# Head 0's value projection joins the interleaved opening key and query products, with the weight staging, PSUM tiles and deferred-work counts reworked to match

A Trainium2 kernel in Tile, reviewed for correctness before it was run.

## The reference

~~~python
import math
import jax, jax.numpy as jnp
from jax import lax
import numpy as np
D_MODEL = 2048
BATCH = 1
SEQ = 512
DEPTH = 1
N_META = 16
ATTN_WIDTH = D_MODEL // 2
CONV_WIDTH = D_MODEL - ATTN_WIDTH
HEAD_DIM = 128
N_ATTN_HEADS = ATTN_WIDTH // HEAD_DIM
CONV_K = 3
D_FF = -(-(8 * D_MODEL) // (3 * 256)) * 256
Q_BLOCK = 128
IN_COLS = 3 * ATTN_WIDTH + 3 * CONV_WIDTH
EPS = 1e-6
kernel_name = "hymba_stickbreak_shortconv_swiglu"
def _rmsnorm(x, g):
    xf = x.astype(jnp.float32)
    y = xf * lax.rsqrt(jnp.mean(xf * xf, axis=-1, keepdims=True) + EPS)
    return (y * g.astype(jnp.float32)).astype(x.dtype)
def _stick_breaking_block(q_blk, k_ctx, v_ctx, q_start):
    nq = q_blk.shape[1]
    nk = k_ctx.shape[1]
    z = jnp.einsum('bqhd,bkhd->bhqk', q_blk.astype(jnp.float32),
                   k_ctx.astype(jnp.float32)) / math.sqrt(HEAD_DIM)
    qpos = q_start + jnp.arange(nq)
    kpos = jnp.arange(nk)
    causal = kpos[None, :] < qpos[:, None]
    log_beta = jax.nn.log_sigmoid(z)
    log_keep = jnp.where(causal, jax.nn.log_sigmoid(-z), 0.0)
    log_pass = lax.cumsum(log_keep, axis=3, reverse=True) - log_keep
    w = jnp.where(causal, jnp.exp(log_beta + log_pass), 0.0)
    o = jnp.einsum('bhqk,bkhd->bqhd', w, v_ctx.astype(jnp.float32))
    return o.astype(q_blk.dtype)
def _stick_breaking_attention(q, k, v):
    bounds = [(0, N_META)] + [(N_META + i * Q_BLOCK, N_META + (i + 1) * Q_BLOCK)
                              for i in range(SEQ // Q_BLOCK)]
    outs = [_stick_breaking_block(q[:, s:e], k[:, :e], v[:, :e], s) for s, e in bounds]
    return jnp.concatenate(outs, axis=1)
def _causal_dwconv(u, w):
    rhs = w[:, None, :].astype(u.dtype)
    return lax.conv_general_dilated(
        u, rhs, window_strides=(1,), padding=[(CONV_K - 1, 0)],
        dimension_numbers=('NWC', 'WIO', 'NWC'), feature_group_count=u.shape[-1])
def setup_inputs(seed: int = 0) -> dict:
    key = jax.random.key(seed)
    ks = jax.random.split(key, 16)
    f32 = jnp.float32
    def gain(k, shape):
        return 1.0 + 0.02 * jax.random.normal(k, shape, f32)
    return {
        "x": jax.random.normal(ks[0], (BATCH, SEQ, D_MODEL), f32),
        "meta_tokens": jax.random.normal(ks[1], (N_META, D_MODEL), f32),
        "g_mix": gain(ks[2], (DEPTH, D_MODEL)),
        "w_in": jax.random.normal(ks[3], (DEPTH, D_MODEL, IN_COLS), f32) * D_MODEL ** -0.5,
        "g_q": gain(ks[4], (DEPTH, HEAD_DIM)),
        "g_k": gain(ks[5], (DEPTH, HEAD_DIM)),
        "conv_w": jax.random.normal(ks[6], (DEPTH, CONV_K, CONV_WIDTH), f32) * CONV_K ** -0.5,
        "g_attn_out": gain(ks[7], (DEPTH, ATTN_WIDTH)),
        "g_conv_out": gain(ks[8], (DEPTH, CONV_WIDTH)),
        "w_out": jax.random.normal(ks[9], (DEPTH, D_MODEL, D_MODEL), f32) * D_MODEL ** -0.5,
        "g_ffn": gain(ks[10], (DEPTH, D_MODEL)),
        "w_gate": jax.random.normal(ks[11], (DEPTH, D_MODEL, D_FF), f32) * D_MODEL ** -0.5,
        "w_up": jax.random.normal(ks[12], (DEPTH, D_MODEL, D_FF), f32) * D_MODEL ** -0.5,
        "w_down": jax.random.normal(ks[13], (DEPTH, D_FF, D_MODEL), f32) * D_FF ** -0.5,
    }
def reference(x, meta_tokens, g_mix, w_in, g_q, g_k, conv_w, g_attn_out, g_conv_out,
              w_out, g_ffn, w_gate, w_up, w_down):
    b = x.shape[0]
    meta = jnp.broadcast_to(meta_tokens.astype(x.dtype)[None], (b, N_META, D_MODEL))
    h = jnp.concatenate([meta, x], axis=1)
    L = h.shape[1]
    for l in range(DEPTH):
        n = _rmsnorm(h, g_mix[l])
        p = n @ w_in[l]
        q, k, v, gb, gc, u = jnp.split(
            p, np.cumsum([ATTN_WIDTH, ATTN_WIDTH, ATTN_WIDTH, CONV_WIDTH, CONV_WIDTH]), axis=-1)
        q = _rmsnorm(q.reshape(b, L, N_ATTN_HEADS, HEAD_DIM), g_q[l])
        k = _rmsnorm(k.reshape(b, L, N_ATTN_HEADS, HEAD_DIM), g_k[l])
        v = v.reshape(b, L, N_ATTN_HEADS, HEAD_DIM)
        o_attn = _stick_breaking_attention(q, k, v).reshape(b, L, ATTN_WIDTH)
        o_conv = gb * _causal_dwconv(gc * u, conv_w[l])
        o = jnp.concatenate([_rmsnorm(o_attn, g_attn_out[l]),
                             _rmsnorm(o_conv, g_conv_out[l])], axis=-1)
        h = h + o @ w_out[l]
        n2 = _rmsnorm(h, g_ffn[l])
        h = h + (jax.nn.silu(n2 @ w_gate[l]) * (n2 @ w_up[l])) @ w_down[l]
    return h[:, N_META:]
_drawn_inputs = setup_inputs
def setup_inputs(seed=0):
    import zlib
    import numpy as np
    out = dict(_drawn_inputs(seed))
    spreads = {}
    factors = {'g_q': 8.0, 'g_k': 8.0, 'g_attn_out': 5.297, 'g_conv_out': 5.618, 'g_ffn': 5.113}
    for name, (base, spread) in spreads.items():
        noise = np.random.default_rng([zlib.crc32(name.encode()), seed]).standard_normal(out[name].shape)
        drawn = base * np.exp(spread * noise) if base else spread * noise
        out[name] = __import__('jax').numpy.asarray(drawn.astype(out[name].dtype))
    for name, factor in factors.items():
        out[name] = (out[name] * factor).astype(out[name].dtype)
    return out
~~~

## The kernel before

This version passed the check below.

Parts that the change does not touch are left out, as marked.

~~~python
import math
from contextlib import ExitStack, nullcontext
import concourse.bass as bass
import concourse.tile as tile
from concourse import mybir
from concourse.masks import make_identity
from concourse._compat import with_exitstack
F32 = mybir.dt.float32
F32R = mybir.dt.float32r
AF = mybir.ActivationFunctionType
ALU = mybir.AluOpType
PSUM = bass.MemoryType.PSUM
P = 128
D = 2048
SEQ = 512
META = 16
L = META + SEQ
HEADS = 8
FF = 5632
KT = D // P
FT = FF // P
CHUNKS = (4, 6, 6, 6)
T2 = SEQ // 2
EPS = 1e-6
Q0 = [0, 112, 240, 368, 496]
@with_exitstack
def hybrid_layer(ctx: ExitStack, tc: tile.TileContext, xT, w_in, w_out, w_gu, w_down, vecs, out):
    nc = tc.nc
    ve, sc, gp, pe = nc.vector, nc.scalar, nc.gpsimd, nc.tensor
    def open_pool(name, bufs=1, **kw):
        return tc.alloc_tile_pool(name=name, bufs=bufs, reuse_waits="tile", **kw)
    keep = ctx.enter_context(tc.tile_pool(name="keep", bufs=1))
# ... lines 33 to 37 left out
    tmp = open_pool("tmp", side="right")
    pp = open_pool("pp", 2, space=PSUM)
    sm = open_pool("sm", 4, space=PSUM)
    n_tmp = [0]
    def t512(cols=SEQ, tag="t", bufs=6):
        n_tmp[0] += 1
        return tmp.tile([P, cols], F32, tag=tag, bufs=bufs, name=f"tmp{n_tmp[0]}")
    def small(name):
        return sm.tile([P, 512], F32, tag="sm", name=name)
    vec = keep.tile([P, 75], F32, name="vec")
# ... lines 48 to 50 left out
    g_att, g_cnv = vec[:, 32:40], vec[:, 40:48]
    g_q, g_k = vec[:, 48:49], vec[:, 49:50]
    cw = vec[:, 50:74]
    ones = const.tile([P, P], F32, name="ones")
    ve.memset(ones, 1.0)
    one = const.tile([P, 1], F32, name="one")
    ve.memset(one, 1.0)
    warm = small("warm")
    for i in range(10):
        pe.matmul(warm[:, :P], ones, ones, start=True, stop=True)
    ident = const.tile([P, P], F32, name="ident")
    make_identity(nc, ident)
    later = const.tile([P, P], F32, name="later")
# ... lines 64 to 67 left out
    carry = const.tile([P, P], F32R, name="carry")
    ve.tensor_copy(carry, later)
    ve.tensor_copy(carry[0:1, :], ones[0:1, :])
    ones_r = keep.tile([P, P], F32R, name="ones_r")
    ve.tensor_copy(ones_r, ones)
    later_r = const.tile([P, P], F32R, name="later_r")
    ve.tensor_copy(later_r, later)
    gq_s = const.tile([P, 1], F32, name="gq_s")
    ve.tensor_scalar(gq_s, g_q, 1.0 / math.sqrt(P), None, ALU.mult)
    acc_h = hpool.tile([P, SEQ], F32, name="acc_h")
    hpool.tile([P, 24], F32, name="pad_h")
    sw_in = sw.tile([P, 6 * 8 * P], F32, name="sw_in")
    sw_split = sw.tile([P, 6 * 8 * P], F32R, name="sw_split")
    def w_place(t, n, i):
        return t[:, i * n * P : (i + 1) * n * P]
    FIRST = ((0, 2), (2, 4), (4, 8), (8, 12), (12, 16))
    CB = 2
    OUT_TILES = [k + 8 * half for k in range(8) for half in (1, 0)]
    groups_w = [
        [w_in[c, b] for c in (16, *(c + j for j in range(1, HEADS) for c in (8, 0, 16)), 32, 40, *range(24, 24 + CB)) for b in range(2)],
        [w_out[OUT_TILES[2 * i + t], b] for i in range(KT // 2) for t, b in (((0, 0), (1, 0), (0, 1), (1, 1)) if not i else ((0, 0), (0, 1), (1, 0), (1, 1)))],
    ]
    assert all(len(g) % 4 == 0 for g in groups_w)
    pairs = []
    for j in range(1, HEADS):
        pairs.append((8, [w_in[c + j, b] for b in range(2) for c in (32, 40)]))
        if j >= CB and j % 2:
            pairs.append((8, [w_in[c, b] for b in range(2) for c in (23 + j, 24 + j)]))
    CONV = len(pairs)
    def gate_up(f):
        return 8, [w_gu[n, f, k] for k in range(2) for n in range(2)]
    def two_down(j, n):
        return 2 * n, [
            w_down[4 * j + m : 4 * j + m + 3 : 2, k, :, : n * P].rearrange("t p c -> p t c") for k in range(2) for m in range(2)
        ]
    for f in range(FT):
        pairs.append(gate_up(f))
    k0 = CHUNKS[0]
    for j in range(KT // 4):
        pairs.append(two_down(j, k0))
    for n in CHUNKS[1:]:
        for j in range(KT // 2):
            pairs.append((n, [w_down[2 * j + m, k][:, k0 * P : (k0 + n) * P] for k in range(2) for m in range(2)]))
        k0 += n
    QUADS = ("11", "12", "22", "21")
    SIX = CONV + FT + KT // 4
    pieces = [("first", a, b) for a, b in FIRST for _ in range(2)]
    n_first = len(pieces)
    pieces += [("wide", 0, i) for i in range(len(groups_w[0]))]
    pieces += [("pair", i, s) for i in range(CONV) for s in range(7)]
    pieces += [("wide", 1, i) for i in range(len(groups_w[1]))]
    pieces += [("pair", i, s) for i in range(CONV, len(pairs)) for s in range(7)]
    quads, sums, split_w, used, wide, raws = {}, {}, [], [0], {}, []
    S_AHEAD = 2
    READ_FIRST = (*range(CONV + 9, CONV + 13), *range(CONV + FT, SIX))
    latest, opened, cast, put_off = [None], [None], [None], []
    def load_first(i):
        _, a, b = pieces[i]
        at = w_place(sw_in, 8, 2 + (i + 1) % 2 * 2 + a // 8)
        raws.append(at[:, a % 8 * P : (a % 8 + b - a) * P])
        src = w_in[i % 2 * -8 + 8, a // 8][:, a % 8 * P : (a % 8 + b - a) * P]
        tc.keep_in_program_order(nc.sync.dma_start(raws[i], src))
    def quad_place(i, q):
        m = QUADS.index(q)
        return w_place(sw_in, pairs[i][0], m if i < SIX else (4 * (i - SIX) + m) % 6)
    def load_quad(i, q):
        if i < len(pairs):
            n, srcs = pairs[i]
            quads[i, q] = quad_place(i, q)
            src, dst = srcs[("11", "12", "21", "22").index(q)], quads[i, q]
            if len(src.shape) == 3:
                dst = dst.rearrange("p (t c) -> p t c", t=2)
            nc.sync.dma_start(dst, src)
    def load_wide(g, i):
        if i < len(groups_w[g]):
            wide[g, i] = w_place(sw_in, 8, i % 4)
            return nc.sync.dma_start(wide[g, i], groups_w[g][i])
        load_quad((0, CONV)[g], QUADS[i % 4])
    def load_next(i, q):
        m = QUADS.index(q)
        if i == CONV - 1:
            load_wide(1, m)
        elif i < SIX:
            load_quad(i + 1, q)
            if i + 1 == SIX and m == 3:
                load_quad(SIX + 1, QUADS[0])
        else:
            load_quad(i + 1 + (m + 2) // 4, QUADS[(m + 2) % 4])
    def split_quad(src, n, half=None, later=False):
        if half is None:
            at = (len(split_w) + 1) % (S_AHEAD + 1) * 16 * P
            hi, lo = (sw_split[:, at + i * n * P : at + (i + 1) * n * P] for i in range(2))
        else:
            at = half * 8 * P
            hi, lo = (sw_split[:, at + i * 4 * P : at + (i * 4 + n) * P] for i in range(2))
        cast[0] = sc.copy(hi, src)
        def low():
            latest[0] = ve.tensor_tensor(lo, src, hi.bitcast(F32), ALU.subtract)
        if not later:
            low()
        split_w.append((hi, lo))
        return low
    def add_quads(i, name, a, b):
        n = pairs[i][0]
        sums[name] = w_place(sw_in, n, (4 if n == 8 else 6) + ((name == "t3") ^ i % 2))
        return ve.tensor_tensor(sums[name], a, b, ALU.add)
    def add_t3(i, b):
        t3 = add_quads(i, "t3", b["12"], b["22"])
        if i == CONV + 1:
            tc.keep_in_program_order(t3)
        load_next(i, "12")
    def add_last(i, b):
        ve.tensor_tensor(sums["t2"], sums["t2"], b["21"], ALU.add)
        load_next(i, "21")
    FIRST_ORDER = (5, 0, 1, 2, 3, 4, 6)
    def read_first(i):
        return tc.issue_after(opened[0].ins) if i in READ_FIRST else nullcontext()
    def prepare():
        kind, i, s = pieces[len(split_w)]
        with tc.high_priority():
            if kind == "first":
                at = len(split_w)
                split_quad(raws[at], s - i, at % 6)
                if at + 1 == n_first:
                    for i in (2, 3):
                        tc.keep_in_program_order(load_wide(0, i))
                return
            if kind == "wide":
                split_quad(wide[i, s], 8)
                load_wide(i, s + 4)
                return
            n, swapped = pairs[i][0], i in (0, CONV)
            if swapped:
                s = FIRST_ORDER[s]
            b = {q: quads[i, q] for q in ("11", "12", "21", "22") if (i, q) in quads}
            if s == 0:
                if i - 1 in (0, CONV):
                    low = split_quad(b["11"], n, later=True)
                    def rest():
                        low()
                        if i - 1 == CONV:
# ... lines 209 to 213 left out
                    return
                with read_first(i - 1):
                    split_quad(b["11"], n)
                    add_quads(i, "t1", b["11"], b["12"])
                load_next(i, "11")
            elif s == 1:
                with read_first(i - 1):
                    split_quad(sums["t1"], n)
                    sums["t2"] = sums["t1"]
# ... lines 223 to 225 left out
            elif s == 2:
                split_quad(sums["t2"], n)
                if swapped:
                    with tc.issue_after(latest[0].ins):
                        add_t3(i, b)
            elif s == 3:
                with tc.issue_after(cast[0].ins) if i == CONV + 1 else nullcontext():
                    split_quad(b["22"], n)
                load_next(i, "22")
# ... lines 235 to 240 left out
            else:
                if swapped:
                    with tc.issue_after(latest[0].ins):
                        add_last(i, b)
                split_quad(sums["t2"], n)
                if i + 1 == SIX:
                    load_quad(SIX + 1, QUADS[1])
    def next_w():
        ahead = max(min(n_first, used[0] + 6), used[0] + 1 + S_AHEAD)
        if used[0] < n_first:
            ahead = min(ahead, n_first + 1)
        while len(split_w) < min(len(pieces), ahead):
            if n_first < len(split_w) <= n_first + S_AHEAD:
                with tc.issue_after(read_q0[3].ins):
                    prepare()
            else:
                prepare()
        used[0] += 1
        return split_w[used[0] - 1]
    waiting = []
    def after(k_tiles, work):
        waiting.append([k_tiles, work])
    def tick():
        for w in waiting:
            w[0] -= 1
        while any(w[0] <= 0 for w in waiting):
            w = next(w for w in waiting if w[0] <= 0)
            waiting.remove(w)
            w[1]()
    def product_steps(parts, acts, n):
        k, last = 0, n - 1
        while k <= last:
            hi, lo = next_w()
            ws = [(hi[:, a : a + P], lo[:, a : a + P]) for a in range(0, hi.shape[-1], P)]
            for n_part, (ps, a, b) in enumerate(parts):
                for i, (wh, wl) in enumerate(ws):
                    ah, al = acts[k + i]
                    pe.matmul(ps, wh, ah[:, a:b], start=k + i == 0, stop=False)
                    for w, x in ((wl, ah), (wh, al)) if used[0] <= n_first else ((wh, al), (wl, ah)):
                        pe.matmul(ps, w, x[:, a:b], start=False, stop=k + i == last and x is (al if used[0] <= n_first else ah))
                    if (n_part * len(ws) + i + 1) % len(parts) == 0:
                        tick()
            k += len(ws)
            yield
    def product(parts, acts):
        for _ in product_steps(parts, acts, len(acts)):
            pass
    def split(hi, lo, src, eng=ve):
        return sc.copy(hi, src), eng.tensor_tensor(lo, src, hi.bitcast(F32), ALU.subtract)
    def rsqrt(dst, v, n, y=None, t=None, eng=ve, times=None):
        y = t512(n, "r", 3) if y is None else y
        t = t512(n, "r", 3) if t is None else t
        sc.activation(y[:, :n], v, AF.Ln)
        sc.activation(y[:, :n], y[:, :n], AF.Exp, scale=-0.5)
        last = sc.activation(t[:, :n], y[:, :n], AF.Square)
        if times is not None:
            eng.tensor_tensor(y[:, :n], y[:, :n], times, ALU.mult)
        eng.scalar_tensor_tensor(t[:, :n], t[:, :n], -0.5, v, ALU.mult, ALU.mult)
        eng.scalar_tensor_tensor(dst, t[:, :n], 1.5, y[:, :n], ALU.add, ALU.mult)
        return last
    def square_sum(acc, src, first, s=None, eng=gp):
        if first:
            sc.activation(acc, src, AF.Square)
        else:
            s = t512(src.shape[-1], "r", 3)[:, : src.shape[-1]] if s is None else s
            sc.activation(s, src, AF.Square)
            eng.tensor_tensor(acc, acc, s, ALU.add)
    dram = ctx.enter_context(tc.tile_pool(name="dram", bufs=1, space=bass.MemoryType.DRAM))
    accp = open_pool("accp")
    xpool = open_pool("xpool", KT, side="right")
    H = L // 2
    n_tiles = [npool.tile([P, 2, L + 48], F32R, name=f"n{k}")[:, :, 40:] for k in range(KT)]
    n_parts = [[t[:, part] for part in range(2)] for t in n_tiles]
    npool.tile([P, 52], F32, name="pad_n")
    n_hl = []
    accs = [rpool.tile([P, L], F32, name=f"acc_x{i}") for i in range(2)]
    acc = accs[0]
    ms, r, eps_r2, r2 = accs[1], rpool.tile([P, L], F32, name="r"), accs[1], acc
    def x_scale():
        ve.tensor_tensor(acc, acc, accs[1], ALU.add)
        for a in (0, H):
            ps = small(f"ssx{a}")
            pe.matmul(ps[:, :H], ones, acc[:, a : a + H], start=True, stop=True)
            ve.tensor_scalar(ms[:, a : a + H], ps[:, :H], 1.0 / D, EPS, ALU.mult, ALU.add)
# ... lines 325 to 328 left out
    def load_x(k):
        xts.append(xpool.tile([P, L], F32, tag="xt", name=f"xt{k}"))
        nc.sync.dma_start(xts[k], xT[k])
    def split_x(k):
# ... lines 333 to 335 left out
        ve.scalar_tensor_tensor(nl, xts[k], g, nh.bitcast(F32), ALU.mult, ALU.subtract)
        n_hl.append((nh, nl))
    def square_x(k):
        if k < 2:
            sc.activation(accs[k], xts[k], AF.Square)
        else:
            s = t512(L, "r", 3)
            sc.activation(s, xts[k], AF.Square)
            ve.tensor_tensor(accs[k % 2], accs[k % 2], s, ALU.add)
    def flat(ps):
        return ps.rearrange("p a b -> p (a b)")[:, T2 : T2 + L]
    def parts_of_all(ps):
        return [(ps[:, 0, T2:], 0, T2), (ps[:, 1, : L - T2], T2, L)]
    def two(t):
        return t.rearrange("p (a b) -> p a b", a=2)
    def read_qk(ps, g, cols):
        raw = t512(L, "e", 2)[:, :cols]
        s = t512(L, "e2", 2)[:, :cols]
        sc.activation(s, ps, AF.Square)
        last = sc.activation(raw, ps, AF.Copy, scale=g)
        return raw, s, cols, last
    pk0 = pp.tile([P, 2, 512], F32, tag="pp", name="pk0")
    pq0 = pp.tile([P, 2, 512], F32, tag="pp", name="pq0")
    steps = [
        product_steps(parts_of_all(pk0), n_hl, KT),
        product_steps([(pq0[:, 0, :], META, L)], n_hl, KT),
    ]
    for a, b in FIRST:
        for i in range(2):
            load_first(len(raws))
            if a == i == 0:
                load_x(0)
        for k in range(max(a, 1), b):
            load_x(k)
    with tc.high_priority(1 << 20):
        for i in range(2):
            tc.keep_in_program_order(load_wide(0, i))
    for a, b in FIRST:
        for k in range(a, b):
            split_x(k)
        for step in steps:
            next(step)
    read_k0, read_q0 = read_qk(flat(pk0), g_k, L), read_qk(pq0[:, 0, :], gq_s, SEQ)
    for k in range(6):
        square_x(k)
    with tc.issue_after(read_k0[3].ins):
        for k in range(6, KT):
            square_x(k)
    after(16, x_scale)
    xpool.release()
    apool = open_pool("apool", side="right")
    kns = [apool.tile([P, 640], F32, name=f"kn{i}") for i in range(1)]
    for t in kns:
        gp.memset(t[:, L:640], 0.0)
    apool.tile([P, 1344], F32, tag="sp", name="first_sp")
    accp.tile([P, 48], F32, name="pad_acc")
    acc_c = accp.tile([P, SEQ], F32, name="acc_c")
    acc_a = accp.tile([P, SEQ], F32, name="acc_a")
    N = T2 + 2
    C0 = META - 2
    mpool = open_pool("mpool")
    def host(m, name):
        return mpool.tile([P, 8 * N + (48 if m == 0 else 0)], F32R, tag=f"m{m}", name=name)
    hosts = [host(m, f"host{m}") for m in range(2)]
    lent = {}
    for t, row in zip(hosts, ((("kh", 384), ("kl", 384), ("sh", L), ("sl", L)), (("qh", SEQ), ("ql", SEQ), ("bh", 288), ("bl", 288)))):
        at = 0
        for tag, n in row:
            lent[tag] = t[:, at : at + n]
            at += n
    stpool = open_pool("stpool")
    mix_dram = [dram.tile([P, 4, 4, 2 * N], F32R, name=f"mix_dram{m}") for m in range(2)]
    MIX_AT = (1, 2, 0, 3)
    xpool2 = open_pool("xpool2")
    oa_dram = [dram.tile([P, 2, SEQ], F32R, name=f"oa_dram{h}") for h in range(HEADS)]
    def stage(name):
        return stpool.tile([P, 4 * N], F32R, tag="st_o", bufs=2, name=name)
    xs = {}
    def load_mix(k):
        xs[k] = xpool2.tile([P, 4, N], F32, tag="x", name=f"x_mix{k}")
        for m in range(4):
            at = C0 + m % 2 * T2
            tc.keep_in_program_order(nc.sync.dma_start(xs[k][:, m], xT[k + m // 2 * 8][:, at : at + N]))
    def mix_x(k):
        x = xs[k]
# ... lines 421 to 427 left out
        for m in (2, 0):
            st = stage(f"st_x{k}_{m}").rearrange("p (a b n) -> p a b n", a=2, b=2)
            split(st[:, :, 0], st[:, :, 1], x[:, m : m + 2])
            gp.dma_start(mix_dram[k // 4][:, 2 - m : 4 - m, k % 4], st.rearrange("p a b n -> p a (b n)"))
    def qk_norm(read, dst, parts_of, name, at=("sh", "sl")):
        raw, s, cols = read[:3]
        sh, sl = (lent[t][:, :cols] for t in at)
        dst = raw if dst is None else dst
        cuts = [(0, cols)] if cols == SEQ else [(0, T2), (T2, L)]
        split(sh, sl, s)
        def finish():
            v = t512(L, "v", 2)[:, :cols]
            for a, b in cuts:
                q = small(f"ss_{name}{a}")[:, : b - a]
                pe.matmul(q, ones_r, sh[:, a:b], start=True, stop=False)
                pe.matmul(q, ones_r, sl[:, a:b], start=False, stop=True)
                ve.scalar_tensor_tensor(
                    v[:, a:b], q, 1.0 / P, eps_r2[:, L - cols + a : L - cols + b], ALU.mult, ALU.add
                )
            rsqrt(dst, v, cols, times=raw)
            hi, lo, n = parts_of
            split(hi, lo, dst[:, :n])
        return finish
    selected = [None]
    SEG = [(0, 512), (512, 912), (912, 1344)]
    def head(h):
        if h:
            pk = pp.tile([P, 2, 512], F32, tag="pp", name=f"pk{h}")
            product(parts_of_all(pk), n_hl)
        read = read_qk(flat(pk), g_k, L) if h else read_k0
        kn = kns[0]
        kh, kl = lent["kh"], lent["kl"]
        after(8 if h else 19, qk_norm(read, kn[:, :L], (kh, kl, 384), f"k{h}"))
        if h:
            load_mix(h - 1)
            pq = pp.tile([P, 2, 512], F32, tag="pp", name=f"pq{h}")
            product([(pq[:, 0, :], META, L)], n_hl)
        read = read_qk(pq[:, 0, :], gq_s, SEQ) if h else read_q0
        qn, qh, ql = read[0], lent["qh"], lent["ql"]
        after(9 if h else 22, qk_norm(read, None, (qh, ql, SEQ), f"q{h}", ("sh", "sl") if h else ("qh", "ql")))
        pv = pp.tile([P, 2, 512], F32, tag="pp", name=f"pv{h}")
        product(parts_of_all(pv), n_hl)
        vt = t512(L, "e", 2)
        with tc.high_priority(0 if h else 1 << 20):
            ve.tensor_tensor(vt[:, :L], flat(pv), r, ALU.mult)
        after(6 if h else 15, lambda: attend(h, kn, kh, kl, qn, qh, ql, vt))
    def attend(h, kn, kh, kl, qn, qh, ql, vt):
        ta, tb = small(f"va{h}"), small(f"vb{h}")
        for b in range(4):
            pe.transpose(ta[:, b * P : (b + 1) * P], vt[:, b * P : (b + 1) * P], ident)
        pe.transpose(tb[:16, :P], vt[:, 512:L], ident)
        vh = apool.tile([P, 384], F32R, tag="vh", name=f"vh{h}")
        vl = apool.tile([P, 384], F32R, tag="vl", name=f"vl{h}")
        v32 = apool.tile([P, 256], F32, tag="v32", name=f"v32{h}")
        split(vh, vl, ta[:, :384])
        ve.tensor_copy(v32[:, :P], ta[:, 384:512])
        ve.tensor_copy(v32[:16, P:], tb[:16, :P])
        zs = {}
        for b in (2, 1, 0):
            zs[b] = z = small(f"z{h}_{b}")
            kk, q0 = slice(b * P, (b + 1) * P), Q0[b]
            n = SEQ - q0
            pe.matmul(z[:, :n], kh[:, kk], qh[:, q0:], start=True, stop=False)
            pe.matmul(z[:, :n], kh[:, kk], ql[:, q0:], start=False, stop=False)
            pe.matmul(z[:, :n], kl[:, kk], qh[:, q0:], start=False, stop=True)
            if b == 2:
                pe.matmul(z[:, 272:416], kn[:, 384:512], qn[:, 368:], start=True, stop=True)
                pe.matmul(z[:, 416:432], kn[:, 512:640], qn[:, 496:], start=True, stop=True)
        lw = apool.tile([P, 1344], F32, tag="lw", name=f"lw{h}")
        sp = apool.tile([P, 1344], F32, tag="sp", name=f"sp{h}")
        lb = apool.tile([P, 1344], F32, tag="lb", name=f"lb{h}")
        def causal(t, s):
            regions = {0: [(0, 112, 16)], 1: [(0, P, 0)], 2: [(0, P, 0), (272, 400, 0), (416, 432, 0)]}
            for a, b, base in regions[s]:
# ... lines 502 to 505 left out
                )
        hl, ws = [None] * 3, [None] * 3
        for s in (2, 1, 0):
            a, b = SEG[s]
# ... lines 510 to 516 left out
            th = apool.tile([P, b - a], F32R, tag=f"th{s}", name=f"sph{h}_{s}")
            tl = apool.tile([P, b - a], F32R, tag=f"tl{s}", name=f"spl{h}_{s}")
# ... lines 519 to 530 left out
        def sums(s):
            a, b = SEG[s]
            th, tl = hl[s]
            c = small(f"c{h}_{s}")
            if s == 2:
                pe.matmul(c[:, :432], later_r, th, start=True, stop=False)
# ... lines 537 to 542 left out
            if s:
# ... lines 544 to 546 left out
                split(th[0:1, :], tl[0:1, :], lw[0:1, a0:b0])
                after(6, lambda: sums(s - 1))
            ve.tensor_tensor(lb[:, a:b], lb[:, a:b], c[:, : b - a], ALU.subtract)
            sc.activation(lw[:, a:b], lb[:, a:b], AF.Exp)
            causal(lw, s)
            n = (512, 400, 272)[s]
            th = apool.tile([P, b - a], F32R, tag=f"th{s}", name=f"wh{h}_{s}")
            tl = apool.tile([P, b - a], F32R, tag=f"tl{s}", name=f"wl{h}_{s}")
            split(th[:, :n], tl[:, :n], lw[:, a : a + n])
            ws[s] = (th[:, :n], tl[:, :n])
            if s == 0:
                after(11, lambda: mix(ws))
        def mix(ws):
            o = small(f"o{h}")
            for b in range(3):
                kk, q0 = slice(b * P, (b + 1) * P), Q0[b]
# ... lines 563 to 573 left out
            gp.dma_start(oa_dram[h], st)
            if h < HEADS - 1:
                with tc.issue_after(hi.ins), tc.issue_after(lo.ins):
                    mix_x(h)
        after(14, lambda: sums(2))
    for h in range(HEADS):
        head(h)
    def token_scale(acc, dst, count, name, work, eng=ve, in_order=False, later=False):
        sh, sl = work[:2]
        with tc.high_priority(1 << 20 if in_order else 0):
            split(sh, sl, acc, eng)
            ps = small(f"ss_{name}")
            first_sum = pe.matmul(ps, ones_r, sh, start=True, stop=False)
            if in_order:
                tc.keep_in_program_order(first_sum)
            pe.matmul(ps, ones_r, sl, start=False, stop=True)
        def rest(v, y, t):
            ve.tensor_scalar(v, ps, 1.0 / count, EPS, ALU.mult, ALU.add)
            return rsqrt(dst, v, SEQ, y, t, eng)
        return rest if later else rest(*work[2:])
    def cu_product(name):
        ps = pp.tile([P, 2, 512], F32, tag="pp", name=name)
        product([(ps[:, t, :N], C0 + t * T2, C0 + t * T2 + N) for t in range(2)], n_hl)
        return ps
    def conv3(y, cu, j):
# ... lines 599 to 605 left out
    load_mix(7)
    after(19, lambda: mix_x(7))
    pc = cu_product("pc0")
    cu0 = t512(L, "e", 2)[:, : SEQ + 2]
# ... lines 610 to 616 left out
    pb = pp.tile([P, 2, 512], F32, tag="pp", name="pb0")
    product([(pb[:, 0, :], META, L)], n_hl)
    gb0 = t512(L, "v", 2)[:, :SEQ]
    ve.tensor_tensor(gb0, pb[:, 0, :], r[:, META:], ALU.mult)
    assert not waiting
    def mixed_view(t):
        return t[:, : 8 * N].rearrange("p (k a n) -> p k a n", k=4, a=2)
    def load_mixed(t, i, m):
        with tc.high_priority(1 << 20):
            return gp.dma_start(t.rearrange("p k a n -> p k (a n)"), mix_dram[m][:, MIX_AT[i]])
    mixed = [[mixed_view(host(m, f"mixed1_{m}")) for m in range(2)]]
    with tc.issue_after(selected[0].ins):
        for m in range(2):
            load_mixed(mixed[0][m], 0, m)
# ... lines 631 to 634 left out
    ocpool.tile([P, 48], F32, name="pad_oc")
    def oc_slot(i, dt, name):
        return ocpool.tile([P, SEQ], dt, tag=f"oc{i}", name=name)
    OC_ORDER = (0, 1, 2, 3, 4, 5, 7, 6)
# ... lines 639 to 643 left out
    mixed += [[mixp.tile([P, 4, 2, N], F32R, name=f"mixed{i}_{m}") for m in range(2)] for i in (2, 3)]
    for i in (1, 2):
        for m in range(2):
            load = load_mixed(mixed[i][m], i, m)
            if i > 1 or m:
                tc.keep_in_program_order(load)
    ctmp = open_pool("ctmp", side="right")
    def raw_block(kh, th, a=0, n=N):
        at = C0 + th * T2 + a
        return lambda part, k: n_parts[k + 8 * kh][part][:, at : at + n]
    def mixed_block(t, a=0, n=N):
        return lambda part, k: t[k // 4][:, k % 4, part, a : a + n]
# ... lines 656 to 665 left out
    CN = SEQ + 2
    gb1 = oc_slot(7, F32, "gb1")
    pb = pp.tile([P, 2, 512], F32, tag="pp", name="pb1")
    product([(pb[:, 0, :], META, L)], n_hl)
    ve.tensor_tensor(gb1, pb[:, 0, :], r[:, META:], ALU.mult)
    sm.release()
    pp.release()
    xyz = open_pool("xyz", 2, space=PSUM)
    sm = open_pool("sm2", 1, space=PSUM)
    for k in range(8):
        tc.keep_in_program_order(gp.dma_start(n_tiles[k][:, :, C0 + N : C0 + 2 * N], mix_dram[k // 4][:, MIX_AT[3], k % 4].rearrange("p (a n) -> p a n", a=2)))
    sides_c = ctmp.tile([P, 3, N], F32, name="sides_c")
    def wide_product(parts, acts):
# ... lines 679 to 687 left out
    def block_product(ps, act, start):
        hi, lo = next_w()
        i = pieces[used[0] - 1][1]
        m = max(1, ps.shape[-1] // T2)
        cols = ps.shape[-1] // m
        n = pairs[i][0] // m
        for j in range(m):
            p, skip = ps[:, j * cols : (j + 1) * cols], m > 1 or not start
            for k in range(n):
                kk = slice((j * n + k) * P, (j * n + k + 1) * P)
                ah, al = act(0, k), act(1, k)
                opening = pe.matmul(p, hi[:, kk], ah, start=start and j == k == 0, stop=False, skip_group_check=skip)
                if j == k == 0:
                    tc.keep_in_program_order(opening)
                pe.matmul(p, hi[:, kk], al, start=False, stop=False, skip_group_check=skip)
                pe.matmul(p, lo[:, kk], ah, start=False, stop=k == n - 1, skip_group_check=skip)
    between = []
    def go_between():
        if between:
            with tc.high_priority(), tc.issue_after(latest[0].ins):
                between.pop(0)()
    def pair_product(acts, cols, out2, side, fifth=None, hook=None):
        i = pieces[used[0]][1]
        def bank(name):
            return xyz.tile([P, 512], F32, tag=name, name=f"{name}{i}")[:, :cols]
        def read_out(dst, src):
            with tc.high_priority(1 << 20 if i in (CONV, CONV + 1) else 0):
                sc.copy(dst, src)
        y, z, x = bank("y"), bank("z"), bank("x")
        p1, p5, u2 = side
        first = i in (0, CONV)
        if first:
            block_product(y, acts[5], True)
            go_between()
# ... lines 722 to 739 left out
        while put_off:
            with tc.high_priority(), tc.issue_after(opened[0].ins):
                put_off.pop()()
        if fifth:
            fifth()
        if not first:
            block_product(y, acts[5], True)
        return y, lambda: (block_product(x, acts[6], False), x)[1]
    def conv_pair(j, fifth=None):
        u = ctmp.tile([P, CN], F32, tag="cu", bufs=2, name=f"cu{j}")
# ... lines 750 to 756 left out
        ocf[j] = ctmp.tile([P, SEQ], F32, tag="work0", name="y6") if j == 6 else oc_slot(min(j, 6), F32, f"y{j}")
        conv3(ocf[j], u, j)
    def gate_pair(j):
        b1 = ctmp.tile([P, CN], F32, tag="cu", bufs=2, name=f"b{j}")[:, :SEQ]
        b0 = ctmp.tile([P, CN], F32, name=f"b{j - 1}", tag="b0")[:, :SEQ]
        y, last = pair_product(conv_acts(2, T2), T2, [b1[:, t * T2 : (t + 1) * T2] for t in range(2)], [sides_c[:, t, :T2] for t in range(3)])
        ve.tensor_tensor(b1, b1, r[:, META:], ALU.mult)
        gated(ocf[j], j, ocf[j], b1, b1)
        c = sides_c[:, 0, :T2]
        ve.tensor_tensor(c, y, c, ALU.add)
        ve.tensor_tensor(b0[:, :T2], c, r[:, META : META + T2], ALU.mult)
        x = last()
        ve.tensor_tensor(b0[:, T2:], x, r[:, META + T2 :], ALU.mult)
        gated(ocf[j - 1], j - 1, ocf[j - 1], b0, b0)
    waiting_a = []
    def scale_a():
        w = [ctmp.tile([P, SEQ], F32R, tag=f"work{i}", name=f"acc_{i}") for i in (1, 2)]
        waiting_a.append(token_scale(acc_a, acc_a, 1024, "a", w, ve, True, True))
    def scale_a_rest():
        waiting_a.pop()(*(ctmp.tile([P, SEQ], F32, tag=f"work{i}", name=f"work_a{i}") for i in range(3)))
    for j in range(1, HEADS):
        conv_pair(j, scale_a if j == 1 else None)
        if j == 1:
            gated(ocf[1], 1, ocf[1], gb1, gb1)
# ... lines 781 to 790 left out
    oa_last = oapool.tile([P, 4, 2, SEQ], F32R, name="oa_last")
    oa_at += [oa_last[:, h] for h in range(4)]
    for h in range(HEADS):
        gp.dma_start(oa_at[h], oa_dram[h])
    oc_hi = oapool.tile([P, HEADS, SEQ], F32R, name="oc_hi")
# ... lines 796 to 801 left out
    npool.release()
    oa = [(h, oa_at[h][:, 0], oa_at[h][:, 1]) for h in range(HEADS)]
    oc = [(j, oc_hi[:, j], oc_lo[j]) for j in OC_ORDER]
    fpool = open_pool("fpool", side="right")
    hbuf = open_pool("hbuf", side="right")
    def slots(pool, dt, m, n, name, **kw):
        c = 2 * m * n * T2
        t = pool.tile([P, c + 64], dt, name=name, **kw)
# ... lines 810 to 813 left out
    def pad(pool, n):
        pool.tile([P, n // 4], F32, name=f"pad_{pool.name}")
# ... lines 816 to 819 left out
    fx = {i: dram.tile([P, 2, 8, T2], F32R, name=f"fx{i}") for i in (4, 6)}
    def wide_tmp(tag, dt=F32, bufs=1):
        n_tmp[0] += 1
        return hbuf.tile([P, SEQ], dt, tag=tag, bufs=bufs, name=f"w{n_tmp[0]}")
    def scale_c():
        w = (wide_tmp("st", F32R, 2), wide_tmp("st", F32R, 2), t2, wide_tmp("h", bufs=2), t1)
        token_scale(acc_c, acc_c, 1024, "c", w)
    t1, t2 = (w_place(sw_in, 8, 5)[:, n * SEQ : (n + 1) * SEQ] for n in range(2))
    def load_f(s, n):
        for part in range(2):
            gp.dma_start(acts[s][:, part, :n], fx[s][:, part, :n], max_dma_last_dim=4096)
    ps_out = []
    def out_tile():
        i = len(ps_out)
        ps_out.append([[(xyz.tile([P, 512], F32, tag=t, name=f"po{i}{t}"), 0, SEQ)] for t in ("x", "z")])
        if i == KT - 1:
            z, y = ps_out[i][1][0][0], xyz.tile([P, 512], F32, tag="y", name=f"po{i}y")
            ps_out[i][1] = [(y[:, T2:], T2, SEQ), (z[:, :T2], 0, T2)]
    after(3, scale_c)
    for _ in range(2):
        out_tile()
# ... lines 841 to 843 left out
    for i, j in enumerate(OUT_TILES):
        hj = wide_tmp("h", bufs=2)
        gp.dma_start(hj, xT[j][:, META:])
        if 0 < i < KT - 1:
            out_tile()
            for part in range(2):
                wide_product(ps_out[i + 1][part], (oa, oc)[part])
        if i == KT - 2:
# ... lines 852 to 856 left out
            sides = fp.tile([P, 3 * T2], F32, name="sides")
# ... lines 858 to 870 left out
            for s in (4, 6):
                acts[s] = slot(fpool_last, F32R, 8, f"f{s}", f"f{s}")
            with tc.high_priority(1 << 20):
                load_f(4, 7)
        ps = ps_out[i]
        half, k = divmod(j, 8)
        if half == 1:
            src = hbuf.tile([P, 6, T2], F32, tag="src", name=f"src{k}")
# ... lines 879 to 930 left out
        (gp if i < KT - 1 else nc.sync).dma_start(out[j], hj)
    assert not waiting
    acts = [acts[s] for s in range(7)]
    def ffn_pair(acts, c1, c2, fifth=None, hook=None):
        cols = c1.shape[-1]
        side = [sides[:, n * T2 : n * T2 + cols] if cols == T2 or not n else c2[:, 2 - n] for n in range(3)]
# ... lines 937 to 941 left out
    def h_scale():
        w = apool.tile([P, 5, SEQ], F32R, tag="s5", name="work_r")
        a, b = apool.tile([P, 2, SEQ], F32, tag="odd", name="work_a"), apool.tile([P, SEQ], F32, tag="even", name="work_b")
# ... lines 945 to 953 left out
    fd = [[dram.tile([P, 2, n, T2], F32R, name=f"fd{c}_{s}") for s in range(7)] for c, n in enumerate(CHUNKS)]
    at = [(c, k) for c, n in enumerate(CHUNKS) for k in range(n)]
    def store_acts(blks, n, slots, kp):
        t = apool.tile([P, 2, n, T2], F32R, tag=f"s{n}", name=f"s{kp}_{n}")
# ... lines 958 to 966 left out
    AT_ONCE = 3 * CHUNKS[0]
    def gate(f, g1, u1):
# ... lines 969 to 972 left out
        if f % 2 == 0:
            even[0] = even_f = apool.tile([P, 3, T2], F32, tag="even", name=f"even{f}")
# ... lines 975 to 977 left out
        else:
            even_f = even[0]
            odd = apool.tile([P, 5, T2], F32, tag="odd", name=f"odd{f}")
# ... lines 981 to 996 left out
    for f in range(FT):
        g1 = gu_pool.tile([P, 2, T2], F32, tag="c1", name=f"g{f}")
        u1 = gu_pool.tile([P, 2, T2], F32, tag="c2", name=f"u{f}")
# ... lines 1000 to 1019 left out
    d_first = first.tile([P, 4, SEQ], F32, name="d_first")
# ... lines 1021 to 1026 left out
    d = cpool.tile([P, 4, SEQ], F32, name="d")
# ... lines 1028 to 1090 left out
def kernel(**inputs):
# ... lines 1092 to 1127 left out
    args = [nc.dram_tensor(n, v.shape, mybir.dt.from_np(v.dtype), kind="ExternalInput").ap() for n, v in arrays.items()]
    out = nc.dram_tensor("out_T", (KT, P, SEQ), F32, kind="ExternalOutput").ap()
# ... lines 1130 to 1135 left out
~~~

## The change

While x is still arriving, the opening phase is bound by input DMA. The change therefore computes head 0's v product there as well, interleaved chunk by chunk with k and q. The v weights are staged in places 0 and 1 of `sw_in`, which the first wide weights take over as soon as they are split. `pq0` moves to a single-bank tile so that `pk0` and `pv0` can hold the two double-bank slots. The countdowns for `x_scale` and the k and q norms are cut by 15 ticks, because head 0 no longer runs a v product that ticks.

~~~diff
--- before.py
+++ after.py
@@ -83,12 +83,11 @@
     FIRST = ((0, 2), (2, 4), (4, 8), (8, 12), (12, 16))
     CB = 2
     OUT_TILES = [k + 8 * half for k in range(8) for half in (1, 0)]
     groups_w = [
-        [w_in[c, b] for c in (16, *(c + j for j in range(1, HEADS) for c in (8, 0, 16)), 32, 40, *range(24, 24 + CB)) for b in range(2)],
+        [w_in[c, b] for c in (*(c + j for j in range(1, HEADS) for c in (8, 0, 16)), 32, 40, *range(24, 24 + CB)) for b in range(2)],
         [w_out[OUT_TILES[2 * i + t], b] for i in range(KT // 2) for t, b in (((0, 0), (1, 0), (0, 1), (1, 1)) if not i else ((0, 0), (0, 1), (1, 0), (1, 1)))],
     ]
-    assert all(len(g) % 4 == 0 for g in groups_w)
     pairs = []
     for j in range(1, HEADS):
         pairs.append((8, [w_in[c + j, b] for b in range(2) for c in (32, 40)]))
         if j >= CB and j % 2:
@@ -110,9 +109,9 @@
             pairs.append((n, [w_down[2 * j + m, k][:, k0 * P : (k0 + n) * P] for k in range(2) for m in range(2)]))
         k0 += n
     QUADS = ("11", "12", "22", "21")
     SIX = CONV + FT + KT // 4
-    pieces = [("first", a, b) for a, b in FIRST for _ in range(2)]
+    pieces = [("first", a, b) for a, b in FIRST for _ in range(3)]
     n_first = len(pieces)
     pieces += [("wide", 0, i) for i in range(len(groups_w[0]))]
     pieces += [("pair", i, s) for i in range(CONV) for s in range(7)]
     pieces += [("wide", 1, i) for i in range(len(groups_w[1]))]
@@ -122,11 +121,11 @@
     READ_FIRST = (*range(CONV + 9, CONV + 13), *range(CONV + FT, SIX))
     latest, opened, cast, put_off = [None], [None], [None], []
     def load_first(i):
         _, a, b = pieces[i]
-        at = w_place(sw_in, 8, 2 + (i + 1) % 2 * 2 + a // 8)
+        at = w_place(sw_in, 8, 4 - i % 3 * 2 + a // 8)
         raws.append(at[:, a % 8 * P : (a % 8 + b - a) * P])
-        src = w_in[i % 2 * -8 + 8, a // 8][:, a % 8 * P : (a % 8 + b - a) * P]
+        src = w_in[(8, 0, 16)[i % 3], a // 8][:, a % 8 * P : (a % 8 + b - a) * P]
         tc.keep_in_program_order(nc.sync.dma_start(raws[i], src))
     def quad_place(i, q):
         m = QUADS.index(q)
         return w_place(sw_in, pairs[i][0], m if i < SIX else (4 * (i - SIX) + m) % 6)
@@ -154,9 +153,9 @@
         else:
             load_quad(i + 1 + (m + 2) // 4, QUADS[(m + 2) % 4])
     def split_quad(src, n, half=None, later=False):
         if half is None:
-            at = (len(split_w) + 1) % (S_AHEAD + 1) * 16 * P
+            at = (len(split_w) + 2) % (S_AHEAD + 1) * 16 * P
             hi, lo = (sw_split[:, at + i * n * P : at + (i + 1) * n * P] for i in range(2))
         else:
             at = half * 8 * P
             hi, lo = (sw_split[:, at + i * 4 * P : at + (i * 4 + n) * P] for i in range(2))
@@ -187,11 +186,11 @@
         with tc.high_priority():
             if kind == "first":
                 at = len(split_w)
                 split_quad(raws[at], s - i, at % 6)
-                if at + 1 == n_first:
-                    for i in (2, 3):
-                        tc.keep_in_program_order(load_wide(0, i))
+                if at % 3 == 2 and s in (8, KT):
+                    for n in (s // 8 - 1, s // 8 + 1):
+                        tc.keep_in_program_order(load_wide(0, n))
                 return
             if kind == "wide":
                 split_quad(wide[i, s], 8)
                 load_wide(i, s + 4)
@@ -354,35 +353,34 @@
         sc.activation(s, ps, AF.Square)
         last = sc.activation(raw, ps, AF.Copy, scale=g)
         return raw, s, cols, last
     pk0 = pp.tile([P, 2, 512], F32, tag="pp", name="pk0")
-    pq0 = pp.tile([P, 2, 512], F32, tag="pp", name="pq0")
+    pq0 = small("pq0")
+    pv0 = pp.tile([P, 2, 512], F32, tag="pp", name="pv0")
     steps = [
         product_steps(parts_of_all(pk0), n_hl, KT),
-        product_steps([(pq0[:, 0, :], META, L)], n_hl, KT),
+        product_steps([(pq0, META, L)], n_hl, KT),
+        product_steps(parts_of_all(pv0), n_hl, KT),
     ]
     for a, b in FIRST:
-        for i in range(2):
+        for i in range(3):
             load_first(len(raws))
             if a == i == 0:
                 load_x(0)
         for k in range(max(a, 1), b):
             load_x(k)
-    with tc.high_priority(1 << 20):
-        for i in range(2):
-            tc.keep_in_program_order(load_wide(0, i))
     for a, b in FIRST:
         for k in range(a, b):
             split_x(k)
         for step in steps:
             next(step)
-    read_k0, read_q0 = read_qk(flat(pk0), g_k, L), read_qk(pq0[:, 0, :], gq_s, SEQ)
+    read_k0, read_q0 = read_qk(flat(pk0), g_k, L), read_qk(pq0, gq_s, SEQ)
     for k in range(6):
         square_x(k)
     with tc.issue_after(read_k0[3].ins):
         for k in range(6, KT):
             square_x(k)
-    after(16, x_scale)
+    after(1, x_scale)
     xpool.release()
     apool = open_pool("apool", side="right")
     kns = [apool.tile([P, 640], F32, name=f"kn{i}") for i in range(1)]
     for t in kns:
@@ -456,18 +454,20 @@
             product(parts_of_all(pk), n_hl)
         read = read_qk(flat(pk), g_k, L) if h else read_k0
         kn = kns[0]
         kh, kl = lent["kh"], lent["kl"]
-        after(8 if h else 19, qk_norm(read, kn[:, :L], (kh, kl, 384), f"k{h}"))
+        after(8 if h else 4, qk_norm(read, kn[:, :L], (kh, kl, 384), f"k{h}"))
         if h:
             load_mix(h - 1)
             pq = pp.tile([P, 2, 512], F32, tag="pp", name=f"pq{h}")
             product([(pq[:, 0, :], META, L)], n_hl)
         read = read_qk(pq[:, 0, :], gq_s, SEQ) if h else read_q0
         qn, qh, ql = read[0], lent["qh"], lent["ql"]
-        after(9 if h else 22, qk_norm(read, None, (qh, ql, SEQ), f"q{h}", ("sh", "sl") if h else ("qh", "ql")))
-        pv = pp.tile([P, 2, 512], F32, tag="pp", name=f"pv{h}")
-        product(parts_of_all(pv), n_hl)
+        after(9 if h else 7, qk_norm(read, None, (qh, ql, SEQ), f"q{h}", ("sh", "sl") if h else ("qh", "ql")))
+        pv = pv0
+        if h:
+            pv = pp.tile([P, 2, 512], F32, tag="pp", name=f"pv{h}")
+            product(parts_of_all(pv), n_hl)
         vt = t512(L, "e", 2)
         with tc.high_priority(0 if h else 1 << 20):
             ve.tensor_tensor(vt[:, :L], flat(pv), r, ALU.mult)
         after(6 if h else 15, lambda: attend(h, kn, kh, kl, qn, qh, ql, vt))
~~~

## The check

The check is the build for the chip, then a run in the instruction-level simulator with its race detector on. The run must end, and the outputs must be finite and agree with the reference within bounds. The ways it can end:

A. it passes
B. a data race: two accesses to the same memory (SBUF, PSUM or DRAM) that nothing orders, a PSUM bank conflict among them
C. a semaphore race: a wait that different increments can meet, or an increment or clear that is not ordered with a wait and can change what the wait sees
D. deadlock or hang: instructions wait on each other for ever, whether the build finds the cycle, the simulator stops, or the run times out
E. NaN or inf turns up in an output or on the way
F. wrong values: finite, but they differ from the reference by more than the check allows
G. a read of memory that was never written or still holds another tile's data, or an access out of bounds
H. the build refuses the kernel: no space, an operand or instruction that the hardware rules do not allow, or a check of the builder such as low-precision accumulation
I. the chip stops the program with an error

## The review, before the run

**Staging in `sw_in`.** `4 - i % 3 * 2 + a // 8` puts k in places 4 and 5, q in 2 and 3, v in 0 and 1. The source index `(8, 0, 16)[i % 3]` matches. Wide 0 and 2 are loaded after v piece 8 (`s == 8`), when v's and q's first halves have been split. Wide 1 and 3 follow piece 14. Each load lands on bytes whose readers were already emitted, so this is safe.

**`sw_split` rotation.**
- First pieces use half `at % 6`, so pieces 9 to 14 sit in halves 3, 4, 5, 0, 1, 2.
- Piece 15 goes to `(15 + 2) % 3 = 2`, over pieces 10 and 11. It is prepared at `used = 13`, after both were consumed.
- Piece 16 goes to slot 0 (pieces 12, 13) and piece 17 to slot 1 (pieces 9, 14), both at `used = 15`. `read_q0` exists by then. Safe.

**Group 0 is now 50 pieces, not a multiple of 4.** `load_wide(0, 50..53)` loads quads 22, 21, 11, 12 into places 2, 3, 0, 1, which wide 46 to 49 have just left. All four are registered before pair 0 is prepared. Dropping the assertion is harmless here.

**PSUM.** `pp` uses 4 banks and `sm` uses 4. `pq0` needs exactly 512 columns. `pk1` takes `pk0`'s slot, and `pq1` needs `pv0` to be released.

**Deferred work is the least trusted place.** `r` is written only in `x_scale`, which runs only from `tick()`, and up to head 0's `vt` multiply `tick()` is called only inside `product_steps`.
- Before: `after(16, x_scale)` was followed by head 0's own `product(parts_of_all(pv), n_hl)`. That product gives 8 ticks per wide piece over two pieces, 16 in all. `x_scale` was therefore emitted on its last tick, just before `ve.tensor_tensor(vt[:, :L], flat(pv), r, ALU.mult)`.
- Now: `after(1, x_scale)` is registered after all five rounds of the opening generators. Head 0 runs no product (`pv = pv0`; the product is under `if h:`), so there are zero ticks before `vt`. The first tick comes in `pk1`, in `head(1)`.

The `vt` multiply is therefore traced while `r` has no writer. Tile orders accesses as the program states them, so it sees no read-after-write edge. It sees a write-after-read edge instead, which makes `x_scale`'s write of `r` wait for `vt`. The `high_priority(1 << 20)` around `vt` cannot repair that. The other shifted counts, 4 and 7, stay after `x_scale`, so only this use of `r` is misplaced.

**How it would surface.** `r` gets its slot at its first write, so `vt` names a tile that has no data and no slot yet. The direct outcome is a refused read of an unwritten tile.

A build deadlock is the close rival:
- `vt` is the third tile of tag `"e"` with 2 buffers, so it waits for k0's `raw`.
- `raw` is last read in k0's `finish`, by the multiply in `rsqrt`. That multiply must follow the `Square` into `t`.
- `y` and `t` come from tag `"r"` with 3 buffers. If `x_scale` takes its default `y` and `t` there, it holds two until `r` is written, and that write waits for `vt`. This closes a cycle.

If the read did reach the simulator, the unwritten bytes would be NaN.

**Numerics and shapes.** The v product keeps the opening order of the split terms, and its parts match `flat(pv)`. Nothing here gives finite but wrong values.

Chances: A 4%, B 2%, C 1%, D 34%, E 8%, F 2%, G 43%, H 5%, I 1%.

Forecast: G.

## The result

The version deadlocked.

~~~text
DeadlockException: Deadlock detected!
Tile tmp19_594 (needed by I-595, InstTensorTensor from kernel.py::472) is waiting for a slot of tag 'e' of pool 'tmp' (bufs=2); all of that tag's slots are held by tmp1_507, tmp3_511.
Tile pq1_834 (needed by I-838, InstMatmult from kernel.py::277) is waiting for a slot of tag 'pp' of pool 'pp' (bufs=2); all of that tag's slots are held by pk1_596, pv0_150.
Tile tmp24_653 (needed by I-656, InstActivation from kernel.py::294) is waiting for a slot of tag 'r' of pool 'tmp' (bufs=3); all of that tag's slots are held by tmp20_616, tmp21_617, tmp23_652.
If the tiles on a line above must be live at the same time, raise bufs= for their tag or give some of them another tag.
  line 1130, in kernel: with tile.TileContext(nc) as tc:
~~~

## The repair

A later version passed the same check. Against the failing version:

~~~diff
--- before.py
+++ after.py
@@ -461,22 +461,28 @@
             pq = pp.tile([P, 2, 512], F32, tag="pp", name=f"pq{h}")
             product([(pq[:, 0, :], META, L)], n_hl)
         read = read_qk(pq[:, 0, :], gq_s, SEQ) if h else read_q0
         qn, qh, ql = read[0], lent["qh"], lent["ql"]
         after(9 if h else 7, qk_norm(read, None, (qh, ql, SEQ), f"q{h}", ("sh", "sl") if h else ("qh", "ql")))
         pv = pv0
         if h:
             pv = pp.tile([P, 2, 512], F32, tag="pp", name=f"pv{h}")
             product(parts_of_all(pv), n_hl)
-        vt = t512(L, "e", 2)
-        with tc.high_priority(0 if h else 1 << 20):
-            ve.tensor_tensor(vt[:, :L], flat(pv), r, ALU.mult)
-        after(6 if h else 15, lambda: attend(h, kn, kh, kl, qn, qh, ql, vt))
+        vts = []
+        def scale_v():
+            vts.append(t512(L, "e", 2))
+            with tc.high_priority(0 if h else 1 << 20):
+                ve.tensor_tensor(vts[0][:, :L], flat(pv), r, ALU.mult)
+        if h:
+            scale_v()
+        else:
+            after(5, scale_v)
+        after(6 if h else 15, lambda: attend(h, kn, kh, kl, qn, qh, ql, vts[0]))
     def attend(h, kn, kh, kl, qn, qh, ql, vt):
         ta, tb = small(f"va{h}"), small(f"vb{h}")
         for b in range(4):
             pe.transpose(ta[:, b * P : (b + 1) * P], vt[:, b * P : (b + 1) * P], ident)
         pe.transpose(tb[:16, :P], vt[:, 512:L], ident)
         vh = apool.tile([P, 384], F32R, tag="vh", name=f"vh{h}")
         vl = apool.tile([P, 384], F32R, tag="vl", name=f"vl{h}")
         v32 = apool.tile([P, 256], F32, tag="v32", name=f"v32{h}")
         split(vh, vl, ta[:, :384])
~~~

## Why

The fault is that the change lets head 0's `vt` multiply be traced before anything writes `r`. `r` is written in `x_scale`, and `x_scale` runs from `tick()`, whose one caller in the printed code up to head 0's `vt` multiply is `product_steps`. The change registers `after(1, x_scale)` after the opening generators have finished. It also removes head 0's own v product with `pv = pv0`. No tick therefore falls between that registration and `ve.tensor_tensor(vt[:, :L], flat(pv), r, ALU.mult)`.

In the earlier version the v product gave 16 ticks, and `after(16, x_scale)` fired on the last of them, before `vt`.

**Who is who.** The `t512` counter names the tiles.
- `read_qk` for k0 makes `tmp1` (raw, tag `"e"`) and `tmp2`. For q0 it makes `tmp3` (raw) and `tmp4`.
- `square_x` for k = 2 to 15 makes 14 tiles of tag `"r"`, `tmp5` to `tmp18`.
- `vt` is `tmp19`. By the hunk header, line 472 is its multiply, I-595.
- Next in code order comes `pk1_596`. On its product's first tick comes `x_scale`, and `tmp20_616` and `tmp21_617` fit its `rsqrt` taking the default `y` and `t`.
- On tick 4 comes k0's `finish`: `tmp22` is `v`, `tmp23` is `y`, `tmp24` is `t`. Counted back, line 294 is `last = sc.activation(t[:, :n], y[:, :n], AF.Square)`, which is `t`'s first write.

**The cycle.** The code order is the `vt` multiply, then `x_scale`, then k0's `finish`.
1. The `vt` multiply waits for an `"e"` slot. `tmp1` and `tmp3` hold both.
2. `tmp1` is last read in k0's `finish`, by the multiply with `times`. That multiply overwrites `y`, so it follows the `Square` that reads `y`.
3. The `Square` waits for an `"r"` slot. `tmp20`, `tmp21` and its own `y` hold all three.
4. `tmp20` and `tmp21` are held until the last step of that `rsqrt`, which reads both and is taken to write `r`. That write follows, in code order, the `vt` multiply's read of `r`, so it waits for the `vt` multiply.

The `pq1` line is a consequence: `pv0` cannot be released until the `vt` multiply has read it.

Slot pressure alone is not the fault. In the passing version `vt` was also the third `"e"` tile, and k0's `finish` also came later in code, at tick 19. What differs is that `r`'s write preceded `vt` there.

**The repair.** `scale_v` holds both the `t512` call and the multiply, and `after(5, scale_v)` runs it for head 0 on tick 5 of `pk1`'s product. Ticks 1 (`x_scale`) and 4 (k0's `finish`) are then already traced. The read of `r` follows its write, step 4 vanishes, and `tmp1`'s last reader precedes `vt` in code. This cures the fault, since head 0's v now has a true dependency on `r`.

The `vts` list only carries the tile to `attend`, which runs at tick 15. The `if h: scale_v()` branch leaves the other heads as they were. The `high_priority` is unchanged.

Raising `bufs` for `"e"`, as the message suggests, would free the slot but leave `r` read before it is written (not run).

**Not settled.** The end of `x_scale` is left out, so its write of `r` is inferred, and `tmp20` and `tmp21` are placed there by counting. The edge from the `vt` multiply to the write of `r` is inferred and not printed. How the tool treats a tile read before its first write is not shown.

## On a chip

This version never becomes a program for the chip, because the build stops. If slots were added so that it built, nothing would make head 0's multiply wait for `r`, and it would scale v by whatever that SBUF held; this rests on the code's order and was not run.

## The review in hindsight

The review named the cause and spelled out the very cycle in the message, but chose another letter, G at 43% against D at 34%. The deciding correct step was counting ticks: "there are zero ticks before `vt`".

The step that went wrong is "The direct outcome is a refused read of an unwritten tile." It assumed that the multiply gets far enough for its read to be judged. Nothing shown here says that the build judges such a read, and the simulator runs only after the build, while a deadlock over slots is found when the kernel is built. The review's own chain put `vt` behind an `"e"` slot, so that wait had to be resolved before the read could run.

One link was rightly left conditional, "If `x_scale` takes its default `y` and `t` there", because those lines are left out above. With that link open, a substantial share for G was fair. The order of the check's stages still favoured D whenever the link held.

The note that "`pq1` needs `pv0` to be released" also appears in the message, as a consequence.

## What to carry to other kernels

When work is deferred by a countdown, and a change removes or moves the loop that counts, recount the ticks between each registration and the first use of what the deferred work writes. A reader traced before its writer gets the reverse edge, and a high priority does not turn it round. Then follow that reversed edge through the slot counts: if the reader needs a slot that frees only after the late writer's own scratch tiles are released, the build can deadlock before the unwritten read is ever run.
